# A change to a kernel

A Trainium2 kernel in raw Bass for eight cores. Each change is traced through the code before it is run; then its result is given, and at the end why.

## The inputs

From the reference program:

~~~python
D_MODEL = 1024
BATCH = 8
SEQ = 4096
DEPTH = 1
D_RNN = 1024
RNN_BLOCKS = 16
RNN_BLOCK_W = D_RNN // RNN_BLOCKS
CONV_W = 4
LRU_C = 8.0
N_Q_HEADS = 16
N_KV_HEADS = 4
GROUP = N_Q_HEADS // N_KV_HEADS
HEAD_DIM = 64
D_ATTN = N_Q_HEADS * HEAD_DIM
D_KV = N_KV_HEADS * HEAD_DIM
WINDOW = 128
BLOCK = 128
ALIBI_MAX_BIAS = 8.0
N_BRANCH = 2
EPS = 1e-6
SPLIT_SIZES = (D_RNN, D_RNN, D_ATTN, D_KV, D_KV, D_ATTN, N_BRANCH * D_MODEL)
D_IN = sum(SPLIT_SIZES)
SPLIT_POINTS = tuple(int(v) for v in np.cumsum(SPLIT_SIZES)[:-1])
def setup_inputs(seed: int = 0) -> dict:
    key = jax.random.key(seed)
    ks = jax.random.split(key, 16)
    f32 = jnp.float32
    x = jax.random.normal(ks[0], (BATCH, SEQ, D_MODEL), f32)
    pre_norm_g = 1.0 + 0.05 * jax.random.normal(ks[1], (DEPTH, D_MODEL), f32)
    w_in = jax.random.normal(ks[2], (DEPTH, D_MODEL, D_IN), f32) * D_MODEL ** -0.5
    b_gate = 0.01 * jax.random.normal(ks[3], (DEPTH, N_BRANCH * D_MODEL), f32)
    conv_w = jax.random.normal(ks[4], (DEPTH, CONV_W, D_RNN), f32) * CONV_W ** -0.5
    conv_b = 0.01 * jax.random.normal(ks[5], (DEPTH, D_RNN), f32)
    w_rg_a = jax.random.normal(ks[6], (DEPTH, RNN_BLOCKS, RNN_BLOCK_W, RNN_BLOCK_W), f32) * RNN_BLOCK_W ** -0.5
    b_rg_a = 0.01 * jax.random.normal(ks[7], (DEPTH, RNN_BLOCKS, RNN_BLOCK_W), f32)
    w_rg_x = jax.random.normal(ks[8], (DEPTH, RNN_BLOCKS, RNN_BLOCK_W, RNN_BLOCK_W), f32) * RNN_BLOCK_W ** -0.5
    b_rg_x = 0.01 * jax.random.normal(ks[9], (DEPTH, RNN_BLOCKS, RNN_BLOCK_W), f32)
    a0 = jax.random.uniform(ks[10], (DEPTH, D_RNN), f32, minval=0.9, maxval=0.999)
    a_base = a0 ** (1.0 / LRU_C)
    lru_lambda = jnp.log(a_base) - jnp.log1p(-a_base)
    attn_sinks = 0.5 * jax.random.normal(ks[11], (DEPTH, N_Q_HEADS), f32)
    w_rnn_out = jax.random.normal(ks[12], (DEPTH, D_RNN, D_MODEL), f32) * D_RNN ** -0.5
    w_attn_out = jax.random.normal(ks[13], (DEPTH, D_ATTN, D_MODEL), f32) * D_ATTN ** -0.5
    w_out = jax.random.normal(ks[14], (DEPTH, D_MODEL, D_MODEL), f32) * D_MODEL ** -0.5
    post_norm_g = 1.0 + 0.05 * jax.random.normal(ks[15], (DEPTH, D_MODEL), f32)
    return {"x": x, "pre_norm_g": pre_norm_g, "w_in": w_in, "b_gate": b_gate,
            "conv_w": conv_w, "conv_b": conv_b, "w_rg_a": w_rg_a, "b_rg_a": b_rg_a,
            "w_rg_x": w_rg_x, "b_rg_x": b_rg_x, "lru_lambda": lru_lambda,
            "attn_sinks": attn_sinks, "w_rnn_out": w_rnn_out, "w_attn_out": w_attn_out,
            "w_out": w_out, "post_norm_g": post_norm_g}
~~~

## The kernel

This version passes the check below. Parts that the changes do not touch are left out, as marked.

~~~python
import numpy as np
from contextlib import ExitStack
import concourse.bass as bass
import concourse.mybir as mybir
from concourse.bass_utils import run_bass_kernel_spmd
F32 = mybir.dt.float32
BF16 = mybir.dt.bfloat16
AF = mybir.ActivationFunctionType
ALU = mybir.AluOpType
D = 1024
T = 4096
TC = 512
NCH = T // TC
EPS = 1e-6
N_CORES = 8
NP = 38
NRING = 6
NEG = -1.0e30
PV_CW = 0
PV_CB = 32
PV_BA = 40
PV_BX = 48
PV_LAM = 56
PV_BG = 64
PV_QS = 80
PV_SINK = 88
PV_N = 104
SLOPES = [2.0 ** (-8.0 * (i + 1) / 16.0) for i in range(16)]
DC_HBA, DC_HBX, DC_HBG, DC_S, DC_HS, DC_NSINK = 0, 8, 16, 32, 40, 48
P_K, P_Q, P_V, P_RX, P_AG, P_RG, P_ML, P_MO, P_O = 0, 1, 5, 6, 10, 14, 18, 26, 34
SEMS = """setup_v setup_a identf ident tiles bank0 bank1 bank2 bank3 bank4 bank5
 ld_pv ld_gpre ld_gpost ld_dmask ld_wga ld_wgx
 ws0 ws1 ws2 ws3 ws4 ws5 xt0 xt1 xres0 xres1 st0 st1
 ssf rs1 rstf h
 xrh cst cv0 cva cvb_ cv cvb a e2 w hm u y hst tg ygr
 agt s_full stt ex rc snk yg kprev vprev
 mrg osq ssr ssr1 ssr2 ob""".split() + ["cast%d" % i for i in range(21)]
CASTS = [(0, 1), (1, 2), (2, 3), (5, 6), (6, 7), (10, 11), (11, 12), (14, 15), (7, 8), (3, 5), (15, 16), (8, 10), (16, 18), (12, 14), (18, 20),
         (26, 28), (20, 23), (28, 31), (23, 26), (31, 34), (34, 38)]
def cast_of(piece):
    for i, (p0, p1) in enumerate(CASTS):
        if p0 <= piece < p1:
            return i
def head(p, h, i):
    return 8 * p + 4 * (i // 2) + 2 * h + i % 2
def steps(nch):
    for tt in range(4):
        yield "Fs", 0, tt
    for tt in range(4):
        yield "Ft", 0, tt
    for n in range(nch + 1):
        cur, old, nxt = n < nch, n > 0, n + 1 < nch
        def merge(m):
            if old:
                yield "ML", n - 1, m
                yield "MO", n - 1, m
        def out(*ks):
            if old:
                for k in ks:
                    yield "O", n - 1, k
        def ahead(ph, *tts):
            if nxt:
                for tt in tts:
                    yield ph, n + 1, tt
        def rx(i):
            yield "RX", n, 2 * i
            yield "RX", n, 2 * i + 1
            yield "CV", n, 2 * i
            yield "CV", n, 2 * i + 1
        def gates(i):
            yield "CB", n, 2 * i
            yield "GA", n, 2 * i
            yield "CB", n, 2 * i + 1
            yield "GA", n, 2 * i + 1
        def rec(i):
            yield "RG", n, 2 * i
            yield "RS", n, i
            yield "RG", n, 2 * i + 1
            yield "RY", n, 2 * i
            yield "RY", n, 2 * i + 1
        if not cur:
            yield "T", n - 1, 14
            yield "T", n - 1, 15
            yield "ML", n - 1, 0
            yield "PV", n - 1, 7
            yield "ML", n - 1, 1
            yield "YT", n - 1, 7
            yield "MO", n - 1, 0
            yield "MO", n - 1, 1
            for m in range(2, 8):
                yield from merge(m)
            yield from out(*range(8))
            continue
        proj = {
            0: [("Q", n, 2), ("Q", n, 3)],
            1: [("V", n, 0), ("V", n, 1), *rx(0)],
            2: [("AG", n, 0), ("AG", n, 1), ("AG", n, 2), ("AG", n, 3), *gates(0)],
            3: [*merge(0), *rec(0)],
            4: [*merge(1), *rx(1)],
            5: [("Q", n, 4), ("Q", n, 5), *merge(2)],
            6: [*gates(1), ("Q", n, 6), ("Q", n, 7), *rec(1)],
            7: [*merge(3), *rx(2)],
            8: [*merge(4), *gates(2)],
            9: [*merge(5), *rec(2)],
            10: [("AG", n, 4), ("AG", n, 5), ("AG", n, 6), ("AG", n, 7)],
            11: [*rx(3), *merge(6)],
            12: [*gates(3), *merge(7), *ahead("Fs", 0, 1)],
            13: [*rec(3), *out(0, 1)],
            14: [*out(2), *ahead("Ft", 0, 1), *ahead("Fs", 2, 3), *out(3, 4)],
            15: [*out(5, 6), *ahead("Ft", 2, 3), *out(7)],
        }
        yield "K", n, 0
        yield "Q", n, 0
        yield "Q", n, 1
        yield "K", n, 1
        for k in range(16):
            u = k // 2
            prev = (n, u - 1) if u else (n - 1, 7)
            yield "S", n, k
            if prev[0] >= 0:
                if k % 2 == 0:
                    yield "T", prev[0], 2 * prev[1]
                    yield "T", prev[0], 2 * prev[1] + 1
                else:
                    yield "PV", prev[0], prev[1]
                    if u == 0:
                        yield "VP", n - 1, 0
            yield from proj[k]
            if prev[0] >= 0 and k % 2:
                yield "YT", prev[0], prev[1]
            if k == 7:
                yield "KP", n, 0
        yield "KP", n, 1
def ring_tiles(ph, ch, i):
    if ph == "GA":
        return [("ga", ch, i), ("gx", ch, i)]
    if ph == "ML":
        return [("ml", ch, 2 * i), ("ml", ch, 2 * i + 1)]
    if ph == "MO":
        return [("mo", ch, 2 * i), ("mo", ch, 2 * i + 1)]
    if ph in ("RX", "RG", "K", "Q", "V", "AG", "T", "PV", "YT", "O", "Ft"):
        return [(ph, ch, i)]
    return []
def pieces_of(ph, i):
    if ph == "RX":
        return [P_RX + i // 2]
    if ph == "RG":
        return [P_RG + i // 2]
    if ph == "K":
        return [P_K]
    if ph == "V":
        return [P_V]
    if ph == "Q":
        return [P_Q + i // 2]
    if ph == "AG":
        return [P_AG + i // 4 * 2, P_AG + i // 4 * 2 + 1]
    if ph == "ML":
        return [P_ML + i]
    if ph == "MO":
        return [P_MO + i]
    if ph == "O":
        return [P_O + i % 2 * 2, P_O + i % 2 * 2 + 1]
    return []
def build_program(nch=NCH):
    nc = bass.Bass("TRN2", target_bir_lowering=False)
    def inp(name, shape):
        return nc.dram_tensor(name, shape, F32, kind="ExternalInput").ap()
    x = inp("x", [T, D])
    wP = inp("wP", [NP, 128, 8, 256])
    wG = inp("wG", [2, 128, 8, 128])
    pvec = inp("pvec", [128, PV_N])
    gbc = inp("gbc", [2, 128, 1024])
    dmask_d = inp("dmask", [128, 2, 256])
    out = nc.dram_tensor("out", [T, D], F32, kind="ExternalOutput").ap()
    scr = nc.dram_tensor("scr", [NP, 128, 8, 256], BF16, kind="Internal").ap()
# ... lines 176 to 187 left out
    hb = [sb("hb%d" % i, [128, 1024], BF16) for i in range(2)]
    xres = [sb("xres%d" % i, [128, 1024], F32) for i in range(2)]
    ot = [sb("ot%d" % i, [128, 1024], F32) for i in range(2)]
    junk = sb("junk", [128, 512], BF16)
    hT = [sb("hT%d" % i, [128, 8, TC], BF16) for i in range(2)]
# ... lines 193 to 198 left out
    SC = [sb("SC%d" % i, [128, 4, 257], F32) for i in range(2)]
# ... lines 200 to 208 left out
    TG = [sb("TG%d" % i, [128, TC], F32) for i in range(2)]
# ... lines 210 to 215 left out
    rstf = sb("rstf", [128, 4], F32)
    sso = sb("sso", [128, 8], F32)
    nhalf = sb("nhalf", [128, 1], F32)
    nm = [sb("nm%d" % i, [128, 4], F32) for i in range(2)]
    den = [sb("den%d" % i, [128, 8], F32) for i in range(2)]
    rden = [sb("rden%d" % i, [128, 8], F32) for i in range(2)]
    BK = [nc.alloc_psum_tensor("bk%d" % i, [128, 512], F32) for i in range(6)]
    SB = [nc.alloc_psum_tensor("sbk%d" % i, [128, 512], F32) for i in range(2)]
    def P(H):
        return probs[H % 3]
    def PT(U):
        return PTb[U % 2]
    def M(n, k):
        return Mt[n % 2 * 2 + k][:]
    def A(n):
        return At[n % 2][:]
    def W(n):
        return Wt[n % 2][:]
    order = list(steps(nch))
    ring = {}
    for ph, ch, i in order:
        for key in ring_tiles(ph, ch, i):
            t = len(ring)
            ring[key] = (t, t % 6, t // 6)
    uses, use_of, last_tile = [], {}, []
    for ph, ch, i in order:
        for p in pieces_of(ph, i):
            if (ch, p) not in use_of:
                use_of[ch, p] = len(uses)
                uses.append(p)
                last_tile.append(0)
            last_tile[use_of[ch, p]] = ring[ring_tiles(ph, ch, i)[-1]][0]
    def bank(key):
        return BK[ring[key][1]]
    with ExitStack() as es:
        S = {name: es.enter_context(nc.semaphore("s_" + name)) for name in SEMS}
        block = es.enter_context(nc.Block())
        def freed(key):
            return S["bank%d" % ring[key][1]]
        def wait_room(e, key):
            t, b, k = ring[key]
            if k:
                e.wait_ge(S["bank%d" % b], k)
        def wait_tile(e, key):
            e.wait_ge(S["tiles"], ring[key][0] + 1)
        def wait_read(e, key):
            t, b, k = ring[key]
            e.wait_ge(S["bank%d" % b], k + 1)
        @block.sync
        def _(e):
            e.dma_start(out=pv[:], in_=pvec).then_inc(S["ld_pv"], 16)
            issued = 0
            def load_x(ch, tt):
                N = ch * 4 + tt
                if N >= 2:
                    e.wait_ge(S["h"], N - 1)
                e.dma_start(out=xt[N % 2][:], in_=x[N * 128:(N + 1) * 128, :]).then_inc(S["xt%d" % (N % 2)], 16)
            def load_res(ch, tt):
                N = ch * 4 + tt
                if N >= 2:
                    e.wait_ge(S["st%d" % (N % 2)], 16 * (N // 2))
                e.dma_start(out=xres[N % 2][:], in_=x[N * 128:(N + 1) * 128, :]).then_inc(S["xres%d" % (N % 2)], 16)
            for ph, ch, i in order:
                for p in pieces_of(ph, i):
                    while issued < min(use_of[ch, p] + NRING, len(uses)):
                        e.wait_ge(S["cast%d" % cast_of(uses[issued])], 16)
                        if issued >= NRING:
                            e.wait_ge(S["tiles"], last_tile[issued - NRING] + 1)
                        s = issued % NRING
                        e.dma_start(out=wring[s][:], in_=scr[uses[issued]]).then_inc(S["ws%d" % s], 16)
                        issued += 1
                if ph == "Fs" and ch == 0:
                    load_x(0, i)
                    if i == 0:
                        e.dma_start(out=gpre[:], in_=gbc[0]).then_inc(S["ld_gpre"], 16)
                    if i == 3:
                        e.dma_start(out=dmask[:], in_=dmask_d).then_inc(S["ld_dmask"], 16)
                        e.dma_start(out=gpost[:], in_=gbc[1]).then_inc(S["ld_gpost"], 16)
                elif ph == "S" and i == 9 and ch + 1 < nch:
                    load_x(ch + 1, 0)
                    load_x(ch + 1, 1)
                elif ph == "Fs" and ch and i < 2:
                    load_x(ch, i + 2)
                elif ph == "MO" and i == 4:
                    load_res(ch, 0)
                    load_res(ch, 1)
                elif ph == "O" and i % 2:
                    N = ch * 4 + i // 2
                    e.wait_ge(S["ob"], N + 1)
                    e.dma_start(out=out[N * 128:(N + 1) * 128, :], in_=xres[N % 2][:]).then_inc(S["st%d" % (N % 2)], 16)
                    if i // 2 < 2:
                        load_res(ch, i // 2 + 2)
            for s in range(2):
                e.wait_ge(S["st%d" % s], 16 * nch * 2)
        @block.tensor
        def _(e):
            def weights(ph, ch, i, j=0):
                k = use_of[ch, pieces_of(ph, i)[j]]
                e.wait_ge(S["ws%d" % (k % NRING)], 16 * (k // NRING + 1))
                return wring[k % NRING]
            def project(key, ws, j, rhs):
                wait_room(e, key)
                for d in range(8):
                    ins = e.matmul(bank(key)[:], lhsT=ws[:, d, j * 128:(j + 1) * 128], rhs=rhs[:, d, :], start=(d == 0), stop=(d == 7))
                ins.then_inc(S["tiles"], 1)
            def AG(ch, i):
                t0 = i % 4 * 128
                wait_room(e, ("AG", ch, i))
                for k in range(2):
                    ws = weights("AG", ch, i, k)
                    for d in range(8):
                        ins = e.matmul(bank(("AG", ch, i))[:, k * 256:(k + 1) * 256], lhsT=hT[ch % 2][:, d, t0:t0 + 128],
                                       rhs=ws[:, d, :], start=(d == 0), stop=(d == 7))
                ins.then_inc(S["tiles"], 1)
            def RX(ch, i):
                project(("RX", ch, i), weights("RX", ch, i), i % 2, hT[ch % 2])
            def RG(ch, i):
                project(("RG", ch, i), weights("RG", ch, i), i % 2, hT[ch % 2])
            def K(ch, i):
                if i == 0:
                    for tt in range(4):
                        wait_read(e, ("Ft", ch, tt))
                project(("K", ch, i), weights("K", ch, i), i, hT[ch % 2])
            def Q(ch, i):
                project(("Q", ch, i), weights("Q", ch, i), i % 2, hT[ch % 2])
            def V(ch, i):
                ws = weights("V", ch, i)
                wait_room(e, ("V", ch, i))
                for k in range(2):
                    t0 = (2 * i + k) * 128
                    for d in range(8):
                        ins = e.matmul(bank(("V", ch, i))[:, k * 256:(k + 1) * 256], lhsT=hT[ch % 2][:, d, t0:t0 + 128],
                                       rhs=ws[:, d, :], start=(d == 0), stop=(d == 7))
                ins.then_inc(S["tiles"], 1)
            def GA(ch, c):
                n = ch * 8 + c
                if n == 0:
                    e.wait_ge(S["ld_wga"], 16)
                    e.wait_ge(S["ld_wgx"], 16)
                e.wait_ge(S["cvb"], n + 1)
                wait_room(e, ("ga", ch, c))
                e.matmul(bank(("ga", ch, c))[:], lhsT=wga[:, c, :], rhs=cvb[n % 2][:], start=True, stop=True).then_inc(S["tiles"], 1)
                wait_room(e, ("gx", ch, c))
                e.matmul(bank(("gx", ch, c))[:], lhsT=wgx[:, c, :], rhs=cvb[n % 2][:], start=True, stop=True).then_inc(S["tiles"], 1)
            def Sc(ch, k):
                u, h = k // 2, k % 2
                p, b = u // 4, u % 4
                H = ch * 16 + k
                wait_read(e, ("Q", ch, 4 * p + 2 * h))
                wait_read(e, ("Q", ch, 4 * p + 2 * h + 1))
                wait_read(e, ("K", ch, p))
                for r in range(2):
                    if H:
                        e.wait_ge(S["stt"], 4 * (H - 1) + 2 * r + 2)
                    pr = slice(r * 64, (r + 1) * 64)
                    for jj in range(2):
                        ins = e.matmul(SB[r][:, jj * 256:(jj + 1) * 256], lhsT=qT[pr, 4 * p + 2 * h + jj, b * 128:(b + 1) * 128],
                                       rhs=kbuf[p][pr, b * 128:b * 128 + 256], start=True, stop=True)
                    ins.then_inc(S["s_full"], 1)
            def Tr(ch, k):
                H = ch * 16 + k
                e.wait_ge(S["ex"], 4 * (H + 1))
                wait_room(e, ("T", ch, k))
                bb = bank(("T", ch, k))[:].bitcast(BF16)
                for i in range(4):
                    for kb in range(2):
                        c0 = ((i // 2 * 2 + kb) * 2 + i % 2) * 128
                        ins = e.transpose(bb[:, c0:c0 + 128], P(H)[:, i, kb * 128:(kb + 1) * 128], ident[:])
                ins.then_inc(S["tiles"], 1)
# ... lines 385 to 400 left out
            def YT(ch, u):
                U = ch * 8 + u
                e.wait_ge(S["yg"], U + 1)
                wait_room(e, ("YT", ch, u))
                bb = bank(("YT", ch, u))[:].bitcast(BF16)
                for c in range(4):
                    ins = e.transpose(bb[:, c * 128:(c + 1) * 128], yg[U % 2][:, c * 128:(c + 1) * 128], ident[:])
                ins.then_inc(S["tiles"], 1)
            def ML(ch, m):
                ws = weights("ML", ch, m)
                project(("ml", ch, 2 * m), ws, 0, hT[ch % 2])
                project(("ml", ch, 2 * m + 1), ws, 1, hT[ch % 2])
            def MO(ch, m):
                ws = weights("MO", ch, m)
                if m == 0:
                    e.wait_ge(S["ygr"], ch * 8 + 8)
                project(("mo", ch, 2 * m), ws, 0, ygr[ch % 2])
                if m == 0:
                    for u in range(8):
                        wait_read(e, ("YT", ch, u))
                project(("mo", ch, 2 * m + 1), ws, 1, yga[ch % 2])
            def O(ch, k):
                tt, hf = k // 2, k % 2
                if k == 0:
                    e.wait_ge(S["mrg"], ch * 8 + 8)
                wait_room(e, ("O", ch, k))
                for j in range(2):
                    ws = weights("O", ch, k, j)
                    for m in range(8):
                        ins = e.matmul(bank(("O", ch, k))[:, j * 256:(j + 1) * 256], lhsT=mrg[:, m, tt * 128:(tt + 1) * 128],
                                       rhs=ws[:, m, :], start=(m == 0), stop=(m == 7))
                ins.then_inc(S["tiles"], 1)
            def Ft(ch, tt):
                N = ch * 4 + tt
                e.wait_ge(S["h"], N + 1)
                if N == 0:
                    e.wait_ge(S["ident"], 1)
                wait_room(e, ("Ft", ch, tt))
                bb = bank(("Ft", ch, tt))[:].bitcast(BF16)
                for d in range(8):
                    ins = e.transpose(bb[:, d * 128:(d + 1) * 128], hb[N % 2][:, d * 128:(d + 1) * 128], ident[:])
                ins.then_inc(S["tiles"], 1)
            e.wait_ge(S["setup_v"], 1)
            for ph, ch, i in order:
                if ph == "RX":
                    RX(ch, i)
                elif ph == "RG":
                    RG(ch, i)
                elif ph == "GA":
                    GA(ch, i)
# ... lines 451 to 454 left out
                elif ph == "V":
                    V(ch, i)
                elif ph == "AG":
                    AG(ch, i)
                elif ph == "S":
                    Sc(ch, i)
# ... lines 461 to 464 left out
                elif ph == "YT":
                    YT(ch, i)
                elif ph == "ML":
                    ML(ch, i)
                elif ph == "MO":
                    MO(ch, i)
                elif ph == "O":
                    O(ch, i)
                elif ph == "Ft":
                    Ft(ch, i)
        @block.scalar
        def _(e):
# ... lines 477 to 480 left out
            for ph, ch, i in order:
                if ph == "Fs":
                    N = ch * 4 + i
                    e.wait_ge(S["xt%d" % (N % 2)], 16 * (N // 2 + 1))
                    if N >= 2:
                        wait_tile(e, ("Ft", (N - 2) // 4, (N - 2) % 4))
                    if N >= 4:
                        e.wait_ge(S["rs1"], N - 3)
                    e.activation(out=hb[N % 2][:], in_=xt[N % 2][:], func=AF.Square, accum_out=ssf[:, N % 4:N % 4 + 1]).then_inc(S["ssf"], 1)
                elif ph == "Ft":
                    wait_tile(e, ("Ft", ch, i))
                    if ch >= 2 and i == 0:
                        wait_tile(e, ("ml", ch - 2, 15))
                    e.activation(out=hT[ch % 2][:, :, i * 128:(i + 1) * 128],
                                 in_=bank(("Ft", ch, i))[:].bitcast(BF16).rearrange("p (d t) -> p d t", d=8),
                                 func=AF.Identity).then_inc(freed(("Ft", ch, i)), 1)
                elif ph == "RX":
                    n = ch * 8 + i
# ... lines 499 to 502 left out
                    e.activation(out=xr[n % 2][:, 3:3 + TC], in_=bank(("RX", ch, i))[:], func=AF.Identity).then_inc(freed(("RX", ch, i)), 1)
                elif ph == "CB":
                    n = ch * 8 + i
                    e.wait_ge(S["cv"], n + 1)
# ... lines 507 to 525 left out
                elif ph == "RS":
                    n = ch * 8 + 2 * i
                    e.wait_ge(S["e2"], n + 2)
                    e.activation(out=e2[:], in_=e2[:], func=AF.Sqrt, scale=-0.25, bias=0.25).then_inc(S["hm"], 1)
                elif ph == "RG":
                    n = ch * 8 + i
                    wait_tile(e, ("RG", ch, i))
                    if n >= 2:
                        e.wait_ge(S["ygr"], n - 1)
                    e.activation(out=TG[n % 2][:], in_=bank(("RG", ch, i))[:], func=AF.Tanh, scale=0.5).then_inc(S["tg"], 1)
                elif ph == "K":
                    wait_tile(e, ("K", ch, i))
# ... lines 538 to 541 left out
                    wait_tile(e, ("Q", ch, i))
# ... lines 543 to 546 left out
                elif ph == "V":
                    wait_tile(e, ("V", ch, i))
                    if ch:
                        e.wait_ge(S["vprev"], ch)
                    e.activation(out=vbuf[:, 1 + 2 * i:3 + 2 * i, :], in_=bank(("V", ch, i))[:].rearrange("p (t d) -> p t d", t=2),
                                 func=AF.Identity).then_inc(freed(("V", ch, i)), 1)
                elif ph == "AG":
                    wait_tile(e, ("AG", ch, i))
                    if ch or i >= 4:
                        e.wait_ge(S["yg"], ch * 8 + i - 3)
                    e.activation(out=sg[i % 4][:], in_=bank(("AG", ch, i))[:], func=AF.Tanh, scale=0.5).then_inc(S["agt"], 1)
                elif ph == "S":
                    H = ch * 16 + i
# ... lines 560 to 563 left out
                    U = ch * 8 + u
# ... lines 565 to 569 left out
                    for k in range(4):
                        c = 4 * (k // 2) + 2 * h + k % 2
                        e.wait_ge(S["stt"], 4 * H + k + 1)
                        e.activation(out=P(H)[:, k, 0:257], in_=SC[s][:, k, :], func=AF.Exp, scale=-1.0, bias=nm[s][:, k:k + 1],
                                     accum_out=den[U % 2][:, c:c + 1]).then_inc(S["ex"], 1)
                elif ph == "T" and i % 2 == 0:
                    U, h = ch * 8 + i // 2, i % 2
                    wait_tile(e, ("T", ch, i))
# ... lines 578 to 582 left out
                elif ph == "YT":
                    p, b = i // 4, i % 4
                    wait_tile(e, ("YT", ch, i))
                    if ch >= 2 and i == 0:
                        wait_tile(e, ("mo", ch - 2, 15))
                    e.activation(out=yga[ch % 2][:, 4 * p:4 * p + 4, b * 128:(b + 1) * 128],
                                 in_=bank(("YT", ch, i))[:].bitcast(BF16)[:, 0:512].rearrange("p (j q) -> p j q", j=4),
                                 func=AF.Identity).then_inc(freed(("YT", ch, i)), 1)
                elif ph == "ML":
                    n = ch * 8 + i
                    if n >= 2:
# ... lines 594 to 598 left out
                elif ph == "O":
                    N, hf = ch * 4 + i // 2, i % 2
                    k = 2 * N + hf
                    wait_tile(e, ("O", ch, i))
                    if k:
# ... lines 604 to 606 left out
                    e.activation(out=junk[:], in_=bank(("O", ch, i))[:], func=AF.Square,
                                 accum_out=sso[:, N % 2 * 2 + hf:N % 2 * 2 + hf + 1]).then_inc(S["osq"], 1)
        @block.vector
        def _(e):
# ... lines 611 to 619 left out
            e.wait_ge(S["ld_pv"], 16)
            e.tensor_scalar(out=dc[:, DC_HBA:DC_HBA + 16], in0=pv[:, PV_BA:PV_BA + 16], scalar1=0.5, scalar2=None, op0=ALU.mult)
            e.tensor_scalar(out=dc[:, DC_HBG:DC_HBG + 16], in0=pv[:, PV_BG:PV_BG + 16], scalar1=0.5, scalar2=None, op0=ALU.mult)
            e.tensor_scalar(out=dc[:, DC_NSINK:DC_NSINK + 16], in0=pv[:, PV_SINK:PV_SINK + 16], scalar1=-1.0, scalar2=None, op0=ALU.mult)
            e.wait_ge(S["setup_a"], 2)
            e.tensor_scalar(out=dc[:, DC_HS:DC_HS + 8], in0=dc[:, DC_S:DC_S + 8], scalar1=-4.0, scalar2=None,
                            op0=ALU.mult).then_inc(S["setup_v"], 1)
            for ph, ch, i in order:
                if ph == "Fs":
                    N = ch * 4 + i
# ... lines 630 to 632 left out
                    e.scalar_tensor_tensor(out=hb[N % 2][:], in0=xt[N % 2][:], scalar=rstf[:, N % 4:N % 4 + 1], in1=gpre[:],
                                           op0=ALU.mult, op1=ALU.mult).then_inc(S["h"], 1)
                elif ph == "CV":
                    n = ch * 8 + i
# ... lines 637 to 639 left out
                    for k in (2, 1, 0):
                        ins = e.scalar_tensor_tensor(out=cacc[n % 2][:], in0=xr[n % 2][:, k:k + TC],
                                                     scalar=pv[:, PV_CW + i * 4 + k:PV_CW + i * 4 + k + 1],
                                                     in1=cacc[n % 2][:], op0=ALU.mult, op1=ALU.add)
                        if k == 2:
                            ins.then_inc(S["cva"], 1)
# ... lines 646 to 651 left out
                elif ph == "GA":
                    n = ch * 8 + i
                    e.wait_ge(S["cv"], n + 1)
                    wait_read(e, ("gx", ch, i))
                    e.scalar_tensor_tensor(out=W(n), in0=W(n), scalar=1.0, in1=cacc[n % 2][:], op0=ALU.add,
                                           op1=ALU.mult).then_inc(S["w"], 1)
                elif ph == "RG":
                    n = ch * 8 + i
                    e.wait_ge(S["tg"], n + 1)
                    e.scalar_tensor_tensor(out=TG[n % 2][:], in0=TG[n % 2][:], scalar=1.0, in1=bank(("RG", ch, i))[:], op0=ALU.add,
                                           op1=ALU.mult).then_inc(freed(("RG", ch, i)), 1)
                elif ph == "RY":
                    n = ch * 8 + i
# ... lines 665 to 667 left out
                    e.tensor_tensor_scan(out=W(n), data0=A(n), data1=W(n), initial=hstate[:, i:i + 1],
                                         op0=ALU.mult, op1=ALU.add).then_inc(S["y"], 1)
                    e.wait_ge(S["y"], n + 1)
                    e.tensor_copy(out=hstate[:, i:i + 1], in_=W(n)[:, TC - 1:TC]).then_inc(S["hst"], 1)
                    wait_read(e, ("RG", ch, i))
                    if ch >= 2:
                        wait_tile(e, ("mo", ch - 2, 14))
                    e.scalar_tensor_tensor(out=ygr[ch % 2][:, i, :], in0=TG[n % 2][:], scalar=0.5, in1=W(n), op0=ALU.mult,
                                           op1=ALU.mult).then_inc(S["ygr"], 1)
                elif ph == "AG":
                    k = ch * 8 + i
                    e.wait_ge(S["agt"], k + 1)
                    e.scalar_tensor_tensor(out=sg[i % 4][:], in0=sg[i % 4][:], scalar=1.0, in1=bank(("AG", ch, i))[:], op0=ALU.add,
                                           op1=ALU.mult).then_inc(freed(("AG", ch, i)), 1)
                elif ph == "S":
                    H = ch * 16 + i
                    u, h, s = i // 2, i % 2, H % 2
                    p = u // 4
                    if H == 0:
                        e.wait_ge(S["ld_dmask"], 16)
                    if H >= 2:
                        e.wait_ge(S["ex"], 4 * (H - 1))
                    if u % 4 == 0:
                        c0 = DC_NSINK + 8 * p + 4 * h
                        if H == 0:
                            e.wait_ge(S["setup_v"], 2)
                        e.tensor_copy(out=SC[s][:, :, 256:257], in_=dc[:, c0:c0 + 4].rearrange("p (a b) -> p a b", b=1)).then_inc(S["snk"], 1)
                    msk = dmask[:, 1, :] if ch == 0 and u % 4 == 0 else dmask[:, 0, :]
                    for k in range(4):
                        hd = 8 * p + 4 * h + k
                        e.wait_ge(S["s_full"], 2 * H + k // 2 + 1)
                        e.tensor_tensor_reduce(out=SC[s][:, k, 0:256], in0=SB[k // 2][:, k % 2 * 256:(k % 2 + 1) * 256], in1=msk,
                                               scale=-SLOPES[head(p, h, k)], scalar=dc[:, DC_NSINK + hd:DC_NSINK + hd + 1],
                                               op0=ALU.add, op1=ALU.min, accum_out=nm[s][:, k:k + 1]).then_inc(S["stt"], 1)
                elif ph == "T" and i % 2:
                    U, h = ch * 8 + i // 2, i % 2
                    wait_tile(e, ("T", ch, i))
                    if U >= 2:
                        wait_tile(e, ("PV", (U - 2) // 8, (U - 2) % 8))
                    e.tensor_copy(out=PT(U)[:, :, h * 256:(h + 1) * 256],
                                  in_=bank(("T", ch, i))[:].bitcast(BF16).rearrange("p (a b) -> p a b", a=4)
                                  ).then_inc(freed(("T", ch, i)), 1)
                elif ph == "PV":
                    p, b, U = i // 4, i % 4, ch * 8 + i
                    e.wait_ge(S["ex"], 8 * (U + 1))
                    if U >= 2:
                        wait_read(e, ("PV", (U - 2) // 8, (U - 2) % 8))
                    e.reciprocal(out=rden[U % 2][:], in_=den[U % 2][:]).then_inc(S["rc"], 1)
                    e.wait_ge(S["rc"], U + 1)
                    wait_tile(e, ("PV", ch, i))
                    if U:
                        e.wait_ge(S["yg"], U)
                    e.tensor_tensor(out=yo[:].rearrange("p (a b) -> p a b", a=8), in0=bank(("PV", ch, i))[:].rearrange("p (a b) -> p a b", a=8),
                                    in1=rden[U % 2][:].rearrange("p (a b) -> p a b", b=1).broadcast_to([128, 8, 64]),
                                    op=ALU.mult).then_inc(freed(("PV", ch, i)), 1)
                    wait_read(e, ("PV", ch, i))
                    wait_read(e, ("AG", ch, i))
                    if U >= 2:
                        wait_tile(e, ("YT", (U - 2) // 8, (U - 2) % 8))
                    e.scalar_tensor_tensor(out=yg[U % 2][:], in0=yo[:], scalar=0.5, in1=sg[i % 4][:], op0=ALU.mult,
                                           op1=ALU.mult).then_inc(S["yg"], 1)
                elif ph == "MO":
                    n = ch * 8 + i
                    for k in range(2):
                        wait_tile(e, ("mo", ch, 2 * i + k))
                        wait_read(e, ("ml", ch, 2 * i + k))
                        e.scalar_tensor_tensor(out=M(n, k), in0=M(n, k), scalar=1.0, in1=bank(("mo", ch, 2 * i + k))[:], op0=ALU.add,
                                               op1=ALU.mult).then_inc(freed(("mo", ch, 2 * i + k)), 1)
                elif ph == "O":
                    N, hf = ch * 4 + i // 2, i % 2
                    if N == 0 and hf == 0:
                        e.wait_ge(S["ld_gpost"], 16)
                    if N >= 2:
                        e.wait_ge(S["ob"], N - 1)
                    e.wait_ge(S["osq"], 2 * N + hf + 1)
                    e.tensor_tensor(out=ot[N % 2][:, hf * 512:(hf + 1) * 512], in0=bank(("O", ch, i))[:],
                                    in1=gpost[:, hf * 512:(hf + 1) * 512], op=ALU.mult).then_inc(freed(("O", ch, i)), 1)
                    if hf == 1:
                        e.wait_ge(S["ssr2"], N + 1)
                        e.wait_ge(S["xres%d" % (N % 2)], 16 * (N // 2 + 1))
                        wait_read(e, ("O", ch, i - 1))
                        wait_read(e, ("O", ch, i))
                        e.scalar_tensor_tensor(out=xres[N % 2][:], in0=ot[N % 2][:], scalar=sso[:, 4 + N % 4:5 + N % 4], in1=xres[N % 2][:],
                                               op0=ALU.mult, op1=ALU.add).then_inc(S["ob"], 1)
        @block.gpsimd
        def _(e):
            e.wait_ge(S["identf"], 1)
            e.affine_select(out=identf[:], in_=identf[:], pattern=[[-1, 128]], compare_op=ALU.not_equal, fill=1.0, base=0,
                            channel_multiplier=1).then_inc(S["identf"], 1)
            for k, (p0, p1) in enumerate(CASTS):
                e.dma_start(out=scr[p0:p1], in_=wP[p0:p1]).then_inc(S["cast%d" % k], 16)
                if k == 0:
                    e.dma_start(out=wga[:], in_=wG[0]).then_inc(S["ld_wga"], 16)
                    e.dma_start(out=wgx[:], in_=wG[1]).then_inc(S["ld_wgx"], 16)
            e.wait_ge(S["setup_v"], 1)
            e.wait_ge(S["ld_pv"], 16)
            for ph, ch, i in order:
                if ph == "Fs":
                    N = ch * 4 + i
                    r = rstf[:, N % 4:N % 4 + 1]
                    e.wait_ge(S["ssf"], N + 1)
                    if N >= 4:
                        e.wait_ge(S["h"], N - 3)
                    e.tensor_scalar(out=r, in0=ssf[:, N % 4:N % 4 + 1], scalar1=1.0 / D, scalar2=EPS, op0=ALU.mult,
                                    op1=ALU.add).then_inc(S["rs1"], 1)
                    e.wait_ge(S["rs1"], N + 1)
                    e.tensor_tensor(out=r, in0=r, in1=nhalf[:], op=ALU.pow).then_inc(S["rstf"], 1)
                elif ph == "RX":
                    n = ch * 8 + i
                    if n >= 2:
                        e.wait_ge(S["cv"], n - 1)
                    if ch:
                        e.wait_ge(S["cst"], n - 7)
                    e.tensor_copy(out=xr[n % 2][:, 0:3], in_=cstate[:, i, 0:3]).then_inc(S["xrh"], 1)
                    wait_read(e, ("RX", ch, i))
                    e.wait_ge(S["xrh"], n + 1)
                    e.tensor_copy(out=cstate[:, i, 0:3], in_=xr[n % 2][:, TC:TC + 3]).then_inc(S["cst"], 1)
                elif ph == "CV":
                    n = ch * 8 + i
                    if n >= 2:
                        e.wait_ge(S["w"], n - 1)
                        e.wait_ge(S["cvb"], n - 1)
                    e.tensor_scalar(out=cacc[n % 2][:], in0=xr[n % 2][:, 3:3 + TC], scalar1=pv[:, PV_CW + i * 4 + 3:PV_CW + i * 4 + 4],
                                    scalar2=pv[:, PV_CB + i:PV_CB + i + 1], op0=ALU.mult, op1=ALU.add).then_inc(S["cv0"], 1)
                elif ph == "GA":
                    n = ch * 8 + i
                    e.wait_ge(S["a"], n + 1)
                    if n >= 2:
                        e.wait_ge(S["u"], n - 1)
                    e.tensor_tensor(out=e2[:, n % 2, :], in0=A(n), in1=A(n), op=ALU.mult).then_inc(S["e2"], 1)
                elif ph == "RY":
                    n = ch * 8 + i
                    e.wait_ge(S["hm"], ch * 4 + i // 2 + 1)
                    e.wait_ge(S["w"], n + 1)
                    e.tensor_tensor(out=W(n), in0=W(n), in1=e2[:, n % 2, :], op=ALU.mult).then_inc(S["u"], 1)
                elif ph == "KP":
                    e.wait_ge(S["s_full"], 32 * ch + 16 * (i + 1))
                    wait_read(e, ("K", ch, i))
                    e.tensor_copy(out=kbuf[i][:, 0:128], in_=kbuf[i][:, TC:TC + 128]).then_inc(S["kprev"], 1)
                elif ph == "VP":
                    wait_tile(e, ("PV", ch, 7))
                    wait_read(e, ("V", ch, 1))
                    e.tensor_copy(out=vbuf[:, 0, :], in_=vbuf[:, 4, :]).then_inc(S["vprev"], 1)
                elif ph == "MO":
                    n = ch * 8 + i
                    wait_read(e, ("mo", ch, 2 * i))
                    wait_read(e, ("mo", ch, 2 * i + 1))
                    if ch and i == 0:
                        wait_tile(e, ("O", ch - 1, 7))
                    e.tensor_tensor(out=mrg[:, i, :], in0=M(n, 0), in1=M(n, 1), op=ALU.add).then_inc(S["mrg"], 1)
                elif ph == "O" and i % 2:
                    N = ch * 4 + i // 2
                    s = sso[:, 4 + N % 4:5 + N % 4]
                    k = N % 2 * 2
                    e.wait_ge(S["osq"], 2 * N + 2)
                    if N >= 4:
                        e.wait_ge(S["ob"], N - 3)
                    e.tensor_tensor(out=s, in0=sso[:, k:k + 1], in1=sso[:, k + 1:k + 2], op=ALU.add).then_inc(S["ssr"], 1)
                    e.wait_ge(S["ssr"], N + 1)
                    e.tensor_scalar(out=s, in0=s, scalar1=1.0 / D, scalar2=4.0 * EPS, op0=ALU.mult, op1=ALU.add).then_inc(S["ssr1"], 1)
                    e.wait_ge(S["ssr1"], N + 1)
                    e.tensor_tensor(out=s, in0=s, in1=nhalf[:], op=ALU.pow).then_inc(S["ssr2"], 1)
    mybir.codegen_inst_isa_subclasses(nc)
    return nc
def _layouts(pre_norm_g, w_in, b_gate, conv_w, conv_b, w_rg_a, b_rg_a, w_rg_x, b_rg_x,
             lru_lambda, attn_sinks, w_rnn_out, w_attn_out, w_out, post_norm_g):
    f = np.float32
    W = np.ascontiguousarray(w_in[0], dtype=f)
    Wd = W.reshape(8, 128, 6656)
    o_rx, o_rg, o_q, o_k, o_v, o_ag, o_ml = 0, 1024, 2048, 3072, 3328, 3584, 4608
    def cols(c0, n):
        return Wd[:, :, c0:c0 + n].transpose(1, 0, 2)
    def headcols(o, t):
        p, j = t // 4, t % 4
        return [cols(o + (8 * p + j) * 64, 64), cols(o + (8 * p + 4 + j) * 64, 64)]
    wr = w_rnn_out[0].reshape(8, 128, 1024).transpose(1, 0, 2)
    wa = w_attn_out[0].reshape(8, 128, 1024).transpose(1, 0, 2)
    def cat(parts):
        return np.concatenate(parts, axis=2)
# ... lines 847 to 885 left out
_NC_CACHE = {}
# ... lines 887 to 901 left out
~~~

## The check

Each version is built for the chip and then run in the instruction-level simulator with its race detector on. The run must end, and the outputs must be finite and agree with the reference within bounds. A version can fail by a data race, a semaphore race, a deadlock, NaN or inf, wrong values, a read of memory that it has not written, or a refusal by the build. The simulator fills memory that was never written with NaN and refuses most reads of bytes that still belong to an earlier tile.

## Change 1, to the kernel above

~~~diff
--- before.py
+++ after.py
@@ -58,6 +58,9 @@
             if old:
                 for k in ks:
                     yield "O", n - 1, k
+        def add(tt, ch=n - 1):
+            if ch >= 0:
+                yield "OB", ch, tt
         def ahead(ph, *tts):
             if nxt:
                 for tt in tts:
@@ -65,17 +68,20 @@
         def rx(i):
             yield "RX", n, 2 * i
             yield "RX", n, 2 * i + 1
+        def conv(i):
             yield "CV", n, 2 * i
             yield "CV", n, 2 * i + 1
+        def cast(i):
+            yield "CB", n, 2 * i
+            yield "CB", n, 2 * i + 1
         def gates(i):
-            yield "CB", n, 2 * i
             yield "GA", n, 2 * i
-            yield "CB", n, 2 * i + 1
             yield "GA", n, 2 * i + 1
+        def rg(i):
+            yield "RG", n, 2 * i
+            yield "RG", n, 2 * i + 1
         def rec(i):
-            yield "RG", n, 2 * i
             yield "RS", n, i
-            yield "RG", n, 2 * i + 1
             yield "RY", n, 2 * i
             yield "RY", n, 2 * i + 1
         if not cur:
@@ -83,31 +89,37 @@
             yield "T", n - 1, 15
             yield "ML", n - 1, 0
             yield "PV", n - 1, 7
+            yield from add(2, n - 2)
             yield "ML", n - 1, 1
+            yield from add(3, n - 2)
             yield "YT", n - 1, 7
             yield "MO", n - 1, 0
             yield "MO", n - 1, 1
             for m in range(2, 8):
                 yield from merge(m)
-            yield from out(*range(8))
+            for tt in range(4):
+                yield from out(2 * tt, 2 * tt + 1)
+                if tt:
+                    yield from add(tt - 1)
+            yield from add(3)
             continue
         proj = {
-            0: [("Q", n, 2), ("Q", n, 3)],
-            1: [("V", n, 0), ("V", n, 1), *rx(0)],
-            2: [("AG", n, 0), ("AG", n, 1), ("AG", n, 2), ("AG", n, 3), *gates(0)],
-            3: [*merge(0), *rec(0)],
-            4: [*merge(1), *rx(1)],
-            5: [("Q", n, 4), ("Q", n, 5), *merge(2)],
-            6: [*gates(1), ("Q", n, 6), ("Q", n, 7), *rec(1)],
-            7: [*merge(3), *rx(2)],
-            8: [*merge(4), *gates(2)],
-            9: [*merge(5), *rec(2)],
-            10: [("AG", n, 4), ("AG", n, 5), ("AG", n, 6), ("AG", n, 7)],
-            11: [*rx(3), *merge(6)],
+            0: [("Q", n, 2), ("Q", n, 3), *rx(0), *add(2, n - 2)],
+            1: [("V", n, 0), ("V", n, 1), *conv(0), *add(3, n - 2)],
+            2: [("AG", n, 0), ("AG", n, 1), ("AG", n, 2), ("AG", n, 3), *cast(0)],
+            3: [*gates(0), *merge(0), *rg(0)],
+            4: [*rec(0), *merge(1), *rx(1)],
+            5: [*conv(1), ("Q", n, 4), ("Q", n, 5), *merge(2), *cast(1)],
+            6: [*gates(1), ("Q", n, 6), ("Q", n, 7), *rg(1)],
+            7: [*rec(1), *merge(3), *rx(2)],
+            8: [*conv(2), *merge(4), *cast(2)],
+            9: [*gates(2), *merge(5), *rg(2)],
+            10: [*rec(2), *rx(3), ("AG", n, 4), ("AG", n, 5), ("AG", n, 6), ("AG", n, 7)],
+            11: [*conv(3), *merge(6), *cast(3)],
             12: [*gates(3), *merge(7), *ahead("Fs", 0, 1)],
-            13: [*rec(3), *out(0, 1)],
-            14: [*out(2), *ahead("Ft", 0, 1), *ahead("Fs", 2, 3), *out(3, 4)],
-            15: [*out(5, 6), *ahead("Ft", 2, 3), *out(7)],
+            13: [*rg(3), *rec(3), *out(0, 1)],
+            14: [*out(2), *ahead("Ft", 0, 1), *ahead("Fs", 2, 3), *out(3), *add(0), *out(4)],
+            15: [*out(5), *ahead("Ft", 2, 3), *add(1), *out(6, 7)],
         }
         yield "K", n, 0
         yield "Q", n, 0
@@ -296,15 +308,15 @@
                     load_x(ch + 1, 1)
                 elif ph == "Fs" and ch and i < 2:
                     load_x(ch, i + 2)
-                elif ph == "MO" and i == 4:
+                elif ph == "ML" and i == 6:
                     load_res(ch, 0)
                     load_res(ch, 1)
-                elif ph == "O" and i % 2:
-                    N = ch * 4 + i // 2
+                elif ph == "OB":
+                    N = ch * 4 + i
                     e.wait_ge(S["ob"], N + 1)
                     e.dma_start(out=out[N * 128:(N + 1) * 128, :], in_=xres[N % 2][:]).then_inc(S["st%d" % (N % 2)], 16)
-                    if i // 2 < 2:
-                        load_res(ch, i // 2 + 2)
+                    if i in (1, 2):
+                        load_res(ch, i + 1)
             for s in range(2):
                 e.wait_ge(S["st%d" % s], 16 * nch * 2)
         @block.tensor
@@ -742,13 +754,14 @@
                     e.wait_ge(S["osq"], 2 * N + hf + 1)
                     e.tensor_tensor(out=ot[N % 2][:, hf * 512:(hf + 1) * 512], in0=bank(("O", ch, i))[:],
                                     in1=gpost[:, hf * 512:(hf + 1) * 512], op=ALU.mult).then_inc(freed(("O", ch, i)), 1)
-                    if hf == 1:
-                        e.wait_ge(S["ssr2"], N + 1)
-                        e.wait_ge(S["xres%d" % (N % 2)], 16 * (N // 2 + 1))
-                        wait_read(e, ("O", ch, i - 1))
-                        wait_read(e, ("O", ch, i))
-                        e.scalar_tensor_tensor(out=xres[N % 2][:], in0=ot[N % 2][:], scalar=sso[:, 4 + N % 4:5 + N % 4], in1=xres[N % 2][:],
-                                               op0=ALU.mult, op1=ALU.add).then_inc(S["ob"], 1)
+                elif ph == "OB":
+                    N = ch * 4 + i
+                    e.wait_ge(S["ssr2"], N + 1)
+                    e.wait_ge(S["xres%d" % (N % 2)], 16 * (N // 2 + 1))
+                    wait_read(e, ("O", ch, 2 * i))
+                    wait_read(e, ("O", ch, 2 * i + 1))
+                    e.scalar_tensor_tensor(out=xres[N % 2][:], in0=ot[N % 2][:], scalar=sso[:, 4 + N % 4:5 + N % 4], in1=xres[N % 2][:],
+                                           op0=ALU.mult, op1=ALU.add).then_inc(S["ob"], 1)
         @block.gpsimd
         def _(e):
             e.wait_ge(S["identf"], 1)
~~~

### Trace

1. Hunks in the diff's order.
   - `steps`: new `add(tt, ch=n - 1)` yields `"OB"` steps, guarded by `ch >= 0`.
   - `rx`, `gates` and `rec` are split into `rx`, `conv`, `cast`, `gates`, `rg`, `rec`. Touches xr, cacc, cvb, W, A, e2, TG and the ring order.
   - Drain branch (`not cur`): `add(2, n - 2)`, `add(3, n - 2)`, then `add(0..3)` among the `O` steps.
   - `proj`: RX moves one slot earlier, the recurrence pieces are spread out, `O` steps are rearranged and `add` is inserted.
   - sync: first residual loads at `"ML"` 6 instead of `"MO"` 4; stores and later loads move to `"OB"` (`ob`, `st0/1`, `xres0/1`).
   - vector: the final multiply-add moves from `O` odd to `"OB"`, with all its waits.

2. Is every `"OB"` produced exactly once, in order of N? Loop n gives OB(n-1,0) in slot 14, OB(n-1,1) in slot 15, and OB(n-2,2), OB(n-2,3) in slots 0 and 1. For n=1, n-2 = -1 yields nothing. For n=8 the drain gives OB(6,2), OB(6,3), then OB(7,0..3). That makes N = 0..31 ascending, 32 increments of `ob`, 16 stores per parity. The final wait is `16 * nch * 2` = 256 = 16×16. The default `n - 1` is bound when `add` is defined inside the loop, so it is current. Counts agree.

3. Do `"OB"` steps disturb other engines? `ring_tiles` and `pieces_of` return `[]` for it: `"OB"` is not a member of the tuple and does not equal `"O"`. Tensor, scalar and gpsimd have no branch for it in the printed lines.

4. ot reuse. Vector `O` waits `e.wait_ge(S["ob"], N - 1)`, that is OB of N-2, and must have issued that OB earlier itself.
   - O(ch,0), N=4ch: needs OB(ch-1,2), issued in slot 0 of the same loop; O0 is in slot 13.
   - O(ch,2): needs OB(ch-1,3), slot 1.
   - O(ch,4): needs OB(ch,0). Slot 14 is `*out(3), *add(0), *out(4)`: before it.
   - O(ch,6): needs OB(ch,1). Slot 15 has `*add(1), *out(6, 7)`: before it.
   - Drain: O4 follows add(0) and O6 follows add(1).
   No self-deadlock, and the overwrite is ordered.

5. OB's reads. The removed block carried waits on `ssr2`, `xres`, and `wait_read` of both halves; all four reappear with indices `2 * i` and `2 * i + 1`. The same-engine read of ot therefore rests on semaphores, as the Trainium skill requires, since the Vector pipeline flush does not by itself make a read-after-write safe. `ssr2` reaches N+1 in gpsimd's `O` odd step, which always precedes the OB in the list.
   sso column `4 + N % 4` now lives longer. Gpsimd rewrites it for N+4 only after `ob >= N+1` in that numbering, so OB N has finished.

6. xres. Load N waits `st >= 16 * (N // 2)`. For N=4ch the required store is N-2 = OB(ch-1,2), issued in loop ch+1 slot 0; the load is at ML(ch,6), slot 11 of that loop. N=4ch+1 needs OB(ch-1,3) from slot 1. At OB(ch,1) sync loads N=4ch+2, needing store 4ch, issued at OB(ch,0). At OB(ch,2) it loads 4ch+3, needing store 4ch+1, issued at OB(ch,1). Example ch=1: N=6 waits 16×3, supplied by stores 0, 2, 4. Each load precedes the OB that consumes it. One DMA per parity semaphore is in flight, so the full-increment rule for DMA semaphores is respected.

7. Can sync block in weight prefetch while vector needs a residual? At a use u, sync issues up to u+5, waiting `last_tile` of use u-1. The O pieces are held from O0 to O7. Call their uses u..u+3: at O0 the second piece waits O6's tile, and at O1 the second piece waits O7's. Sync therefore sits at O1 until tensor completes O7. Does O7 need an OB whose load is not yet issued?
   Tiles around it: O4, PV, O5, Ft2, Ft3, O6, O7. O7 reuses O4's bank, released by vector O4, which needs OB(ch,0). O6 reuses the bank of O3, released earlier. OB0 and OB1 use the two residuals loaded at ML 6, before O0. OB2, the first needing a later load, comes after O7. Ft2 and Ft3 need Fs 2, 3, whose x loads are issued in slot 12. Sync is released. In the drain no uses remain to issue.

8. Other held weights. K's piece spans K0, Q0, Q1, K1; sync at Q0 waits K1's tile. K1 is six tiles after O6 (O6, O7, YT, K0, Q0, Q1, K1). O6 is released by vector after OB1, which needs no new load. AG0's second piece waits AG3, whose scalar gate needs `yg >= 8*ch`, from PV(ch-1,7) in slot 1; AG is in slot 2. All remaining pieces are contiguous, RG now included. Sync cannot be the blocking party here.

9. Ring banks. Every printed tile is released in its own step, and the numbering is recomputed from `order`. New neighbours such as RX after Q3 in slot 0 need only that earlier steps have been read. Scalar RX's lines 499 to 502 are left out; the consumers of the old xr slot are CV of n-2, in an earlier group.

10. Do recurrence groups overlap now? rec(0) is in slot 4 before rx(1); rec(1) in slot 7 before rx(2); rec(2) in slot 10 before rx(3); rec(3) of chunk n-1 in slot 13 before rx(0) of chunk n. At most two channels are live, matching the two slots of xr, cacc, cvb, W, A, e2 and TG.
   - Both CB steps now precede GA0: channels 2i and 2i+1 go to different cvb slots. Tensor GA waits `cvb >= n + 1`; its predecessor in the slot is GA n-2, the previous group. The overwrite guard is in left-out lines, whose text the diff does not alter.
   - Gpsimd CV waits `w >= n - 1` and `cvb >= n - 1`: the previous group, already listed.
   - Gpsimd RX at slot 0 waits `cv >= n - 1` and `cst >= n - 7`; for ch=1, i=0, n=8 these are 7 and 1, both from chunk 0. The history copy for n=8 reads cstate after `cst` 1.

11. RS now follows RG1. It waits `e2 >= n + 2`, from gpsimd GA of both channels, earlier. Scalar RG 2i+1 waits `ygr >= n - 1`, satisfied by RY 2i-1, the previous group. Vector RG writes TG in place after `tg`; RY reads it after `wait_read` of RG. Gpsimd RY waits `hm` for the pair, from the RS just before it. GA of the next pair writes e2 after `u >= n - 1`, whose RY already waited for `hm`, so RS cannot still be touching the slot. Closed.

12. Start-up: RX piece 6 is used before V piece 5, while CASTS issues piece 5 first. Sync waits each piece's own `cast` semaphore, and gpsimd's cast DMAs do not wait for sync's weight loads. The scr reads remain ordered; only time could be lost.

13. Operands: the moved instructions keep their shapes and memories. MO of chunk ch-1 still needs `ygr` 8*ch, reached by RY7 in slot 13 of the previous loop, and YT(7) in slot 1 before merge(0) in slot 3.

14. Weighing: no step left a fault standing. The riskiest new access is the deferred `xres` update of OB 2 and 3 in the following loop; it closes with `e.wait_ge(S["ob"], N - 1)` on ot, the `ob >= N - 3` wait on sso, and the `st` wait in `load_res`. What remains uncertain is the left-out scalar CB, GA and RX guards, though their producers lie in earlier groups. A pass is forecast.

Verdict before the run: it passes the check (chance of passing: 90 in 100).

### Result

The version passed the check.

## Why change 1 passed

A near version deadlocked:

~~~text
DeadlockException: Deadlock detected!
simulate(): machine quiescent with 5 timeline(s) still parked — deadlock:
  Core 0: DVE waits for an instruction of its own.
  Core 0: DVE is stuck at I-18254 (EventSemaphore, just before kernel.py:753): s_ob (Sem163) is 0 and must be >= 1. DVE I-18261 (TensorScalarPtr, kernel.py:761) would add 1, but comes 7 instructions after this wait, on the same engine; 29 more instructions would add to it.
[cut]
~~~

From that version to this one:

~~~diff
--- before.py
+++ after.py
@@ -90,5 +90,7 @@
             yield "ML", n - 1, 0
             yield "PV", n - 1, 7
+            yield from add(2, n - 2)
             yield "ML", n - 1, 1
+            yield from add(3, n - 2)
             yield "YT", n - 1, 7
             yield "MO", n - 1, 0
@@ -117,6 +119,6 @@
             12: [*gates(3), *merge(7), *ahead("Fs", 0, 1)],
             13: [*rg(3), *rec(3), *out(0, 1)],
-            14: [*out(2), *ahead("Ft", 0, 1), *ahead("Fs", 2, 3), *out(3, 4), *add(0)],
-            15: [*out(5, 6), *ahead("Ft", 2, 3), *out(7), *add(1)],
+            14: [*out(2), *ahead("Ft", 0, 1), *ahead("Fs", 2, 3), *out(3), *add(0), *out(4)],
+            15: [*out(5), *ahead("Ft", 2, 3), *add(1), *out(6, 7)],
         }
         yield "K", n, 0
~~~

The easiest break is Vector waiting on itself. The final multiply-add, which raises `ob`, is now its own step `"OB"`, while Vector's `O` step still opens with `e.wait_ge(S["ob"], N - 1)`. From the code: a count that only one in-order engine raises must be raised earlier in that engine's list.

Here `out(3)`, `add(0)`, `out(4)` does that. O4 has N = 4ch+2 and needs `ob` 4ch+1, which is OB(ch,0). In slot 15 `add(1)` stands before `out(6, 7)`; O6 needs 4ch+2.

The near version had `*out(3, 4), *add(0)`. At ch = 0, O4 waits for `ob` >= 1 with `s_ob` 0. The printed code puts `osq`, the `tensor_tensor`, four OB waits and then the multiply-add after that wait: seven instructions, as the message says of I-18261.

The near version's drain also lacked `add(2, n - 2)` and `add(3, n - 2)`, so it had 30 increments, the message's 1 + 29, where this version has 32. Its later stops, O6 before `add(1)` and O(7,0) needing `ob` 27 with 26 raised, were not run.

On a chip. No chip run of this version is shown, and a pass in the simulator leaves that open.

The trace in hindsight. The forecast was right. Step 4 decided it: for each `O` it found the OB needed and its place in Vector's list, which is exactly what the near version breaks. For the drain step 4 names only O4 and O6; O0 and O2 there rest on step 2, which lists OB(6,2) and OB(6,3) in the drain and counts 32.

Step 7 is false in "In the drain no uses remain to issue": the drain uses 20 pieces, of which five were prefetched by chunk 6's O1. Fifteen remain, and the last is issued at ML(7,7). None remains at the drain's `O` steps, so its conclusion stands.

Step 1 is false in "RX moves one slot earlier": that holds for `rx(0)` and `rx(3)`, while `rx(1)` and `rx(2)` stay in slots 4 and 7. Step 8 is false in "All remaining pieces are contiguous": AG4 to AG7 in slot 10 hold their two pieces as AG0 to AG3 do, and at AG4 sync waits for AG7's tile. The Scalar gate of AG7, `yg` 8ch+4, is met by PV(ch,3) in slot 9; what AG7's tile itself waits for is the bank of T(ch,9), which Vector's `T` step releases earlier in slot 10, so that conclusion stands too. Step 9 leaves out one reader of the old `xr` slot, Gpsimd's `cstate` copy in the `RX` step of n-2, which is also in an earlier group.

Steps 9 to 11 leaned partly on left-out Scalar guards (RX, CB, GA); the pass settles those doubts for the simulator only.

To carry over. When an instruction that raises a semaphore is moved into a later step of the same in-order engine, find for each wait on that semaphore the increment that meets it, check that it stands earlier in that engine's list, and recount the total through the drain.
